# A change to a kernel

A Trainium2 kernel in Tile. Each change is traced through the code before it is run; then its result is given, and at the end why.

## The inputs

From the reference program:

~~~python
D_MODEL = 1024
BATCH = 1
SEQ = 256
DEPTH = 1
MIX_WIDTH = D_MODEL
MLA_WIDTH = MIX_WIDTH // 2
RET_WIDTH = MIX_WIDTH - MLA_WIDTH
MLA_HEADS = 4
MLA_NOPE_DIM = 128
MLA_ROPE_DIM = 64
MLA_QK_DIM = MLA_NOPE_DIM + MLA_ROPE_DIM
MLA_V_DIM = MLA_WIDTH // MLA_HEADS
MLA_Q_RANK = 256
MLA_KV_RANK = 128
Q_BLOCK = 128
RET_HEADS = 4
RET_HEAD_DIM = RET_WIDTH // RET_HEADS
RET_CHUNK = 128
MEM_TOKENS = 256
CROSS_HEADS = 4
CROSS_HEAD_DIM = D_MODEL // CROSS_HEADS
N_GROUPS = 4
EXPERTS_PER_GROUP = 8
N_EXPERTS = N_GROUPS * EXPERTS_PER_GROUP
TOP_K = 2
EXPERT_FF = 256
ROPE_BASE = 10000.0
EPS = 1e-6
NEG_INF = -1e30
IN_SPLITS = (MLA_Q_RANK, MLA_KV_RANK, MLA_ROPE_DIM, RET_WIDTH, RET_WIDTH, RET_WIDTH, RET_WIDTH)
IN_COLS = sum(IN_SPLITS)
DEPTH_2 = 2
HEAD_DIM = 64
FOX_HEADS = 8
FOX_WIDTH = FOX_HEADS * HEAD_DIM
POOL_GROUPS = 4
POOL_WINDOWS = (2, 4, 8, 16)
POOL_WIDTH = D_MODEL - FOX_WIDTH
POOL_GROUP_DIM = POOL_WIDTH // POOL_GROUPS
RWKV_HEADS = D_MODEL // HEAD_DIM
def setup_inputs(seed=0):
    out = dict(first_inputs(seed))
    for name, value in second_inputs(seed + 1).items():
        if name != "x":
            out[name + "_2"] = value
    return out
def setup_inputs(seed=0):
    import zlib
    import numpy as np
    out = dict(_drawn_inputs(seed))
    spreads = {}
    factors = {'mla_q_norm_g': 7.082,
     'mla_kv_norm_g': 8.0,
     'mla_q_qk_g': 8.0,
     'mla_k_qk_g': 8.0,
     'ret_gn_g': 13.815,
     'cross_norm_g': 8.0,
     'mem_norm_g': 4.01,
     'cross_q_qk_g': 4.271,
     'cross_k_qk_g': 4.673,
     'hy_f_bias_2': 21.808,
     'hy_q_gain_2': 118.944,
     'hy_k_gain_2': 123.4,
     'rw_k_k_2': 200.0,
     'rw_ln_b_2': 200.0,
     'moe_norm_g': 8.0,
     'router_b_group': 8.0,
     'router_b_expert': 8.0,
     'ffn_norm_2': 3.246,
     'hy_pool_scale_2': 33.063,
     'rw_w0_2': 3.654,
     'rw_w1_2': 8.0,
     'rw_w2_2': 8.0,
     'rw_a0_2': 2.776,
     'rw_a1_2': 3.354,
     'rw_a2_2': 3.321,
     'rw_k_a_2': 20.662,
     'rw_r_k_2': 2.979,
     'rw_ln_w_2': 44.842}
    for name, (base, spread) in spreads.items():
        noise = np.random.default_rng([zlib.crc32(name.encode()), seed]).standard_normal(out[name].shape)
        drawn = base * np.exp(spread * noise) if base else spread * noise
        out[name] = __import__('jax').numpy.asarray(drawn.astype(out[name].dtype))
    for name, factor in factors.items():
        out[name] = (out[name] * factor).astype(out[name].dtype)
    return out
~~~

## The kernel

This version passes the check below. Parts that the changes do not touch are left out, as marked.

~~~python
import math
from contextlib import ExitStack
from itertools import chain
import numpy as np
import concourse.bass as bass
import concourse.tile as tile
from concourse import mybir
F32 = mybir.dt.float32
F32R = mybir.dt.float32r
I32 = mybir.dt.int32
AF = mybir.ActivationFunctionType
ALU = mybir.AluOpType
AX = mybir.AxisListType
PSUM = bass.MemoryType.PSUM
P = 128
# ... lines 16 to 22 left out
def make_consts():
# ... lines 24 to 37 left out
    c["incl"] = np.concatenate([(i[:, None] <= i[None, :]), np.ones((P, P))], axis=1).astype(f32)
    c["sel8"] = np.repeat(np.eye(8), P, axis=1).astype(f32)
    pool = []
    tt = np.arange(T)
# ... lines 42 to 58 left out
    c["sel"] = np.stack([i < 64, i >= 64], axis=1).astype(f32)
# ... lines 60 to 74 left out
ROWS = {
# ... lines 76 to 78 left out
    "rowD": ("hy_q_gain_2", "hy_k_gain_2", "hy_f_bias_2"),
    "rowF": ("rw_ln_w_2", "rw_ln_b_2"),
}
def pack(inp):
    r = {"cols": np.concatenate([np.asarray(inp[n]).reshape(-1, P).T for n, _ in COLS], axis=1)}
# ... lines 84 to 111 left out
class Norm:
    def __init__(self, b, x, gain, pool=None, tag="f"):
        self.b, self.x, self.gain = b, x, gain
        self.f = Feat(b, 8, tag, b.nf, pool)
        self.ss = b.small.tile([P, 2, 2], F32, name=b.nm("nss"))
    def half(self, c):
        b = self.b
        for i in range(2 * c, 2 * c + 2):
# ... lines 120 to 123 left out
            for k in range(2):
# ... lines 125 to 127 left out
                ins = b.nc.scalar.activation(f1, src, AF.Copy, scale=g)
                b.stt(f2, src, g, f1.bitcast(F32), ALU.mult, ALU.subtract)
        self.last = ins.ins
        with b.tc.issue_after(self.last):
            for t in range(2):
                b.act(b.junk()[:, :512], self.x[t][:, c * 512 : c * 512 + 512], AF.Square, accum_out=self.ss[:, t, c : c + 1])
    def factors(self):
        b = self.b
        s = b.t([P, 2], "ssn", 2)
        b.tt(s, self.ss[:, :, 0], self.ss[:, :, 1], ALU.add)
        r = b.rstd(s, 1.0 / D, EPS, b.small.tile([P, 2], F32, name=b.nm("rx")))
        return [r[:, t : t + 1] for t in range(2)]
    def head_eps(self):
        b = self.b
        s = b.t([P, 2], "ssn", 2)
        b.tt(s, self.ss[:, :, 0], self.ss[:, :, 1], ALU.add)
        e = b.small.tile([P, 2], F32, name=b.nm("he"))
        b.ts(e, s, EPS / D, EPS * EPS, ALU.mult, ALU.add)
        return [e[:, t : t + 1] for t in range(2)]
class Block:
    def __init__(self, ctx, tc, I, C, out, dbg=None, phases="ABCDEFG"):
        self.ctx, self.tc, self.nc, self.I, self.C, self.out = ctx, tc, tc.nc, I, C, out
# ... lines 150 to 154 left out
        self.small = e(tc.tile_pool(name="small", bufs=1))
# ... lines 156 to 163 left out
        if "A" in phases or "B" in phases:
            with tc.tile_pool(name="pM", bufs=1, reuse_waits="tile") as self.pm:
# ... lines 166 to 170 left out
                if "B" in phases:
                    if "C" in phases:
# ... lines 173 to 180 left out
        if "C" in phases:
# ... lines 182 to 214 left out
    def nm(self, s="t"):
        self.n += 1
        return f"{s}_{self.n}"
    def t(self, shape, tag, bufs=1, dt=F32):
        pool = self.small if shape[-1] * (shape[1] if len(shape) > 2 else 1) <= 32 else self.side or self.pp
        return pool.tile(list(shape), dt, tag=tag, bufs=bufs, name=self.nm(tag))
    def s2(self, n, p=P):
        return self.pp.tile([P, 512], F32, tag="s2", bufs=self.n2, name=self.nm("s2"))[:p, :n]
    def s4(self, n, p=P):
        return self.pp.tile([P, 1024], F32, tag="s4", bufs=self.n4, name=self.nm("s4"))[:p, :n]
# ... lines 225 to 227 left out
        return self.pb.tile([P, 512], F32, tag="ps", name=self.nm("ps"))[:p, :w]
# ... lines 229 to 243 left out
    def act(self, out, in_, func=AF.Copy, **kw):
        self.nc.scalar.activation(out, in_, func, **kw)
    def tt(self, out, a, b, op):
        self.nc.vector.tensor_tensor(out, a, b, op)
    def stt(self, out, a, s, b, op0=ALU.mult, op1=ALU.mult):
        self.nc.vector.scalar_tensor_tensor(out, a, s, b, op0, op1)
    def ts(self, out, a, s1, s2=None, op0=ALU.mult, op1=None):
        if op1 is None:
            self.nc.vector.tensor_scalar(out, a, s1, None, op0)
        else:
            self.nc.vector.tensor_scalar(out, a, s1, s2, op0, op1)
    def rstd(self, ssq, scale, eps, r=None):
        n = ssq.shape[1]
        v = self.t([P, 16], "rs_v", 4)[:, :n]
        self.ts(v, ssq, scale, eps, ALU.mult, ALU.add)
# ... lines 259 to 272 left out
    def split_to(self, a, b, src):
        self.nc.scalar.copy(a, src)
        self.tt(b, src, a.bitcast(F32), ALU.subtract)
    def vec_b(self, ap, n, tag="vb", bufs=1):
        v = self.pp.tile([P, n], F32, tag=tag, bufs=bufs, name=self.nm(tag))
        self.nc.gpsimd.dma_start(v, ap.partition_broadcast(P))
        return v
# ... lines 280 to 298 left out
    def lin_tm_g(self, f, w, c0, ncol, nk, evac, ts=(0, 1)):
        ps = {t: self.psa(ncol) for t in ts}
        step = min(nk, CW // ncol)
        for k0 in range(0, nk, step):
            kk = min(step, nk - k0)
            w12 = self.wsplit(self.wchunk(w, k0, kk, c0, ncol))
            for k in range(kk):
                for t in ts:
# ... lines 307 to 313 left out
            if k0 + step >= nk:
                for late in [evac(t, ps[t]) for t in ts]:
# ... lines 316 to 318 left out
    def lin_tm(self, *a):
        for _ in self.lin_tm_g(*a):
# ... lines 321 to 323 left out
    def fill(self, n):
        for _ in range(n):
            if next(self.fill_it, self) is self:
# ... lines 327 to 332 left out
    def consts(self):
        nc = self.nc
        base = self.cp.tile([P, 352], F32, name="base")
        nc.scalar.dma_start(base, self.C["base"])
# ... lines 337 to 354 left out
    def to_fm(self, src, nk, f, t, k0=0):
        for b in range(0, nk, 4):
# ... lines 357 to 360 left out
            pv = ps.rearrange("p (k c) -> p k c", k=m)
            self.split_to(*f.blk(k0 + b, m, t * P, (t + 1) * P), pv)
    def new_f(self, nk=8, tag="f", bufs=None):
        return Feat(self, nk, tag, bufs or self.nf)
    def norm_diag(self, x):
        out = []
        for t in range(2):
            ss = self.t([P, 1], "ss", 4)
            self.act(self.junk(), x[t], AF.Square, accum_out=ss)
            r = self.rstd(ss, 1.0 / D, EPS)
            dg = self.t([P, P], "diag", 2)
            self.ts(dg, self.ident, r)
# ... lines 373 to 379 left out
    def spread(self, rs):
        ps = self.psb(T)
        for t in range(2):
            dg = self.t([P, P], "diag", 2)
            self.nc.gpsimd.tensor_tensor(dg, self.ident, rs[t].broadcast_to([P, P]), ALU.mult)
# ... lines 385 to 388 left out
    def ssq_heads(self, src, H, W):
        ss = self.t([P, 16], "ssh", 4)[:, :H]
        if H == 2:
            for h in range(2):
                self.act(self.junk()[:, :W], src[:, h, :], AF.Square, accum_out=ss[:, h : h + 1])
            return ss
        sq = self.s2(512).rearrange("p (h w) -> p h w", h=H)
        self.act(sq, src, AF.Square)
        self.nc.vector.tensor_reduce(ss, sq, AX.X, ALU.add)
        return ss
    def rope_tables(self, rx):
# ... lines 400 to 407 left out
        for t in range(2):
            self.ts(ang[:, t, :], inv, posf[:, t : t + 1])
        kk = self.s2(2 * n).rearrange("p (t n) -> p t n", t=2)
        self.ts(kk, ang, 1.0 / (2 * math.pi))
        magic = 12582912.0
        self.ts(kk, kk, magic, op0=ALU.add)
        self.ts(kk, kk, magic, op0=ALU.subtract)
# ... lines 415 to 420 left out
        self.ts(ang, ang, lim, -lim, ALU.min, ALU.max)
# ... lines 422 to 426 left out
        self.ts(cos, cos, -2.0, 1.0, ALU.mult, ALU.add)
        for tab in (sin, cos):
            for t in range(2):
                nc.gpsimd.tensor_tensor(tab[:, t, 32:], tab[:, t, 32:], rx[t].broadcast_to([P, 64]), ALU.mult)
        self.sin, self.cos = sin, cos
    def rope(self, out, x, t, half, H, off):
        c = self.cos[:, t, off : off + half].unsqueeze(1).broadcast_to([P, H, half])
        s = self.sin[:, t, off : off + half].unsqueeze(1).broadcast_to([P, H, half])
# ... lines 435 to 443 left out
    def softmax(self, ps, n, H, scale, diag=None):
        if diag is None:
            src = ps
        else:
# ... lines 448 to 450 left out
            cb = self.k["causal"].unsqueeze(1).broadcast_to([P, H, P])
# ... lines 452 to 456 left out
        self.ts(nm, mx, -scale)
        p = self.s2(H * n).rearrange("p (h n) -> p h n", h=H)
        sm = self.t([P, 8], "sm", 4)[:, :H]
        for h in range(H):
            self.act(p[:, h, :], src[:, h, :], AF.Exp, bias=nm[:, h : h + 1], scale=scale, accum_out=sm[:, h : h + 1])
        rc = self.t([P, 8], "rc", 4)[:, :H]
        self.nc.vector.reciprocal(rc, sm)
        for h in range(H):
            self.ts(p[:, h, :], p[:, h, :], rc[:, h : h + 1])
        return p
    def phase_a(self, x, with_memory):
        nc, I = self.nc, self.I
        rows = self.vec_b(I["rowA"], 1280, "rowA")
        gq, gkv, gqq, gkk, gg = (rows[:, a:b] for a, b in ((0, 256), (256, 384), (384, 576), (576, 768), (768, 1280)))
        f, rx, _ = self.norm_fm([x[:, 0, :], x[:, 1, :]], self.col["attn_norm_g"])
        self.rope_tables(rx)
        dm = self.t([P, 1024], "retd", 1)
        nc.gpsimd.dma_start(dm, self.C["ret"])
        W = I["w_in"][0]
# ... lines 476 to 479 left out
        for t in range(2):
            ss = self.t([P, 2], "ss", 4)
            sq = self.junk()
            self.act(sq[:, :256], cb[:, t, :256], AF.Square, accum_out=ss[:, 0:1], scale=1.0 / 16)
            self.act(sq[:, 256:384], cb[:, t, 256:384], AF.Square, accum_out=ss[:, 1:2], scale=128.0 ** -0.5)
            r = self.rstd(ss, 1.0, EPS)
            cn = self.t([P, 384], "cn", 2)
            self.stt(cn[:, :256], cb[:, t, :256], r[:, 0:1], gq)
# ... lines 488 to 525 left out
    def junk(self):
        return self.s2(512).bitcast(mybir.dt.bfloat16)
    def lin_res(self, f, w, x, after=None, ts=(0, 1)):
# ... lines 529 to 533 left out
        for c in range(2):
            self.lin_tm(f, w, 512 * c, 512, 8, res(c), ts)
# ... lines 536 to 538 left out
    def mla(self, cb, fc, gq, gk):
        nc, I = self.nc, self.I
# ... lines 541 to 547 left out
        for t in range(2):
            pe = cb[:, t, 384:448]
            sp = self.t([P, 1], "ss", 4)
            self.act(self.junk()[:, :64], pe, AF.Square, accum_out=sp)
            pg = self.t([P, 64], "pg", 2)
            self.tt(pg, pe, gk[:, 128:], ALU.mult)
            pr = self.t([P, 1, 64], "prp", 2)
            self.rope(pr, pg.unsqueeze(1), t, 32, 1, 0)
# ... lines 556 to 569 left out
        def q_evac(h0):
            def go(t, ps):
                qv = ps.rearrange("p (h w) -> p h w", h=2)
                rq = self.rstd(self.ssq_heads(qv, 2, 192), 1.0 / 192, EPS)
                def late():
                    qn = self.t([P, 384], "hn", 4).rearrange("p (h w) -> p h w", h=2)
                    for h in range(2):
                        self.stt(qn[:, h, :], qv[:, h, :], rq[:, h : h + 1], gq)
# ... lines 578 to 583 left out
        def kv_evac(h0):
            def go(t, ps):
# ... lines 586 to 589 left out
                self.ts(ssk2, ssk, sps[t], op0=ALU.add)
                rk = self.rstd(ssk2, 1.0 / 192, EPS)
                def late():
                    kn = self.t([P, 384], "hn", 4)[:, :256].rearrange("p (h w) -> p h w", h=2)
                    for h in range(2):
                        self.stt(kn[:, h, :], kvv[:, h, :P], rk[:, h : h + 1], gk[:, :P])
                    kr = self.t([P, 128], "hr", 4).rearrange("p (h w) -> p h w", h=2)
                    for h in range(2):
                        self.ts(kr[:, h, :], prs[t][:, 0, :], rk[:, h : h + 1])
# ... lines 599 to 616 left out
        def scores(t, h0):
            n = P * (t + 1)
            pv = self.psb(2 * n).rearrange("p (h n) -> p h n", h=2)
            qs = slice(t * P, (t + 1) * P)
            for j in range(2):
                h = h0 + 2 * j
                r = slice(h % 2 * 64, h % 2 * 64 + 64)
                self.mm(pv[:, j, :], qTn[:, h, qs], kTn[:, h, :n], True, False)
                self.mm(pv[:, j, :], qTr[r, h // 2, qs], kTr[r, h // 2, :n], False, True)
            return self.softmax(pv, n, 2, scale, t * P)
# ... lines 627 to 645 left out
    def units(self, scores, turn, us, n, after=None):
# ... lines 647 to 669 left out
        ps = self.psb(512)
# ... lines 671 to 690 left out
    def head_norm(self, dst, gain, c, todo, he):
        def go(t, ps):
            pv = ps.rearrange("p (h w) -> p h w", h=2)
            r = self.rstd(self.ssq_heads(pv, 2, 256), 1.0 / 256, he()[t])
            def late():
                n = self.t([P, 512], "rr", 4)
                for h in range(2):
                    self.stt(n[:, h * 256 : (h + 1) * 256], pv[:, h, :], r[:, h : h + 1], gain)
# ... lines 699 to 708 left out
    def memory(self):
        nc, I = self.nc, self.I
        m = self.pm.tile([P, 2, D], F32, name="mem")
        nc.gpsimd.dma_start(m, I["mem"][0].rearrange("(t p) d -> p t d", p=P))
        rows = self.pm.tile([P, 512], F32, name="rowB")
        nc.gpsimd.dma_start(rows, I["rowB"].partition_broadcast(P))
        gk, self.gcq = rows[:, :256], rows[:, 256:]
        self.ckT = self.pm.tile([P, 8, T], F32, name="ckT")
        self.cv = m
        W = I["cross_w_kv"][0]
        todo = []
        box = {}
        class Lazy:
            def k(_, *a):
# ... lines 723 to 727 left out
        key = lambda c: self.lin_tm_g(f, W, 512 * c, 512, 8, self.head_norm(self.ckT, gk, c, todo, lambda: box["e"]))
        return [self.do(norm), key(0), key(1), self.do(self.turn_heads, todo), val(0), val(1)]
    def phase_b(self, x):
        nc, I = self.nc, self.I
        self.fillers(*self.rest)
        self.fill(2)
        f, _, he = self.norm_fm([x[:, 0, :], x[:, 1, :]], self.col["cross_norm_g"], self.po, "o")
# ... lines 735 to 743 left out
        def scores(t, h0):
            qs = slice(t * P, (t + 1) * P)
            pv = self.psb(512).rearrange("p (h n) -> p h n", h=2)
            for j in range(2):
                for k in range(2):
                    self.mm(pv[:, j, :], qT[:, 2 * (h0 + j) + k, qs], self.ckT[:, 2 * (h0 + j) + k, :], k == 0, k == 1)
            return self.softmax(pv, T, 2, 256.0 ** -0.5)
# ... lines 751 to 762 left out
            for h in (2 * i, 2 * i + 1):
                po = self.psb(512)
                for d in range(2):
                    for k in range(2):
                        self.mm(po[:, d * T : (d + 1) * T], self.cv[:, k, (2 * h + d) * P : (2 * h + d + 1) * P], pT[k][:, h, :], k == 0, k == 1)
                self.split_to(*o.blk(2 * h, 2), po.rearrange("p (h c) -> p h c", h=2))
        self.units(scores, turn, [(0, 0), (1, 0), (0, 2), (1, 2)], 2, after)
        return o
    def cross_out(self, o, x, after=None):
        self.lin_res(o, self.I["cross_w_o"][0], x, after)
        self.sp = None
        self.dump("xB", x)
    we, ring, ahead = {}, (), 18
    def open_experts(self):
        self.pw_ = self.right("pW")
        self.we, self.ahead = {}, 0
        self.ring = [self.pw_.__enter__()] * 18
        self.load_experts(10)
    def load_experts(self, n):
        for i in range(self.ahead, min(self.ahead + n, 192)):
            pool = self.ring[i % (31 + NPC)]
            if pool is self.wp:
                w = pool.tile([P, CW], F32, tag="w", bufs=NRAW, name=self.nm("we"))
            else:
                w = pool.tile([P, CW], F32, tag="we", bufs=self.ring.count(pool), name=self.nm("we"))
            self.nc.sync.dma_start(w, self.I["experts"][i])
            self.we[i] = w.rearrange("p (e c) -> p e c", e=2)
        self.ahead += n
    def phase_c(self, x, o):
        nc, I = self.nc, self.I
        self.n2 = 5
        self.ring += [self.pp] * NPC
        ones = self.ones
        strict, iota = (self.pp.tile([P, n], F32, name="c_" + k) for k, n in (("strict", P), ("iota", 68)))
        wr = self.pp.tile([P, 8, 36], F32, name="wr")
        nc.gpsimd.dma_start(wr, I["router"].rearrange("(k p) c -> p k c", p=P))
        bb = self.vec_b(I["rowC"], 36, "rowC")
        for tl, k in ((strict, "strict"), (iota, "iota")):
            nc.gpsimd.dma_start(tl, self.C[k])
        gain = self.col["moe_norm_g"]
        for k in range(8):
            self.ts(wr[:, k, :], wr[:, k, :], gain[:, k : k + 1])
        xT = [self.t([P, 8, P], "xs", 2) for t in range(2)]
        ss = self.t([P, 2, 2], "ssC")
        pl = self.psb(72).rearrange("p (t e) -> p t e", t=2)
# ... lines 808 to 815 stand in the diff
                pv = ps.rearrange("p (k c) -> p k c", k=4)
# ... lines 817 to 825 stand in the diff
            self.ring += [self.pp] * 8
        else:
            with self.right("pS") as self.sp:
                self.cross_out(o, x, half)
                self.load_experts(NPC)
            self.po_.__exit__(None, None, None)
            p3 = self.right("pX")
            self.ring += [p3.__enter__()] * 8
        self.ring += [self.wp] * 5
        self.load_experts(31 + NPC - self.ahead)
        s2 = self.t([P, 2], "ssD")
        self.tt(s2, ss[:, :, 0], ss[:, :, 1], ALU.add)
        r = self.rstd(s2, 1.0 / D, EPS, self.small.tile([P, 2], F32, name="rC"))
        lg = self.pp.tile([P, 2, 36], F32, name="lg")
        self.tt(lg, pl, r.unsqueeze(2).broadcast_to([P, 2, 36]), ALU.mult)
        route = self.route(lg, bb, iota)
        A = next(route)
        pp = self.psb(64).rearrange("p (t e) -> p t e", t=2)
        self.mm(pp[:, 0, :], strict, A[:, 0, :], True, True)
        self.mm(pp[:, 1, :], strict, A[:, 1, :], True, False)
        self.mm(pp[:, 1, :], ones, A[:, 0, :], False, True)
        pos = self.pp.tile([P, 2, 32], F32, name="pos")
        self.ts(pos, A, -1e6, 1e6, ALU.mult, ALU.add)
        self.tt(pos, pos, pp, ALU.add)
        def slots(g):
            m = self.t([P, 2, 4, 32], "Pm", 2)
# ... lines 852 to 868 stand in the diff
                cnt = self.psb(32)
                with self.tc.issue_after(last.ins):
                    for t in range(2):
                        self.mm(cnt, ones, A[:, t, :], t == 0, t == 1)
                mx = self.pp.tile([P, 1], F32, name="mxc")
                nc.vector.tensor_reduce(mx, cnt, AX.X, ALU.max)
                mxi = self.pp.tile([P, 1], I32, name="mxi")
                nc.vector.tensor_copy(mxi, mx)
                most = nc.values_load(mxi[0:1, 0:1], min_val=0, max_val=T)
                with self.tc.If(most > 32):
                    self.overflow(x, r, gain, over, acc)
            es = slice(4 * g, 4 * g + 4)
            PG = self.t([P, 2, 4, 32], "PG", 2)
            for t in range(2):
                self.tt(PG[:, t], Pm[:, t], Gi[:, t, es].unsqueeze(2).broadcast_to([P, 4, 32]), ALU.mult)
            xs = self.t([P, 8, P], "xs", 2)
            for b in range(2):
                ps = self.psb(512)
                for j in range(4):
                    k = 4 * b + j
# ... lines 889 to 895 stand in the diff
                self.tr(ps[:, t * P : (t + 1) * P], PG[:, t].rearrange("p e s -> p (e s)"))
            nc.vector.tensor_copy(pT, ps)
            gu = self.psb(512)
            for k in range(8):
                w = self.expert(24 * g + 2 * k)
                for j in range(4):
                    self.mm(gu[32 * j : 32 * j + 32, :], xs[:, k, 32 * j : 32 * j + 32], w[j], k == 0, k == 7)
                self.load_experts(2)
            h = self.s2(512)
            self.act(h[:, :256], gu[:, :256], AF.Silu)
            self.tt(h[:, :256], h[:, :256], gu[:, 256:], ALU.mult)
            hT = self.t([P, 2, P], "hT", 2)
            ps = self.psb(256)
            for k in range(2):
                self.tr(ps[:, k * P : (k + 1) * P], h[:, k * P : (k + 1) * P])
            self.act(hT, ps.rearrange("p (k c) -> p k c", k=2))
            for n in range(2):
                py = self.psb(512)
                for k in range(2):
                    w = self.expert(24 * g + 16 + 4 * n + 2 * k)
                    for j in range(4):
                        self.mm(py[32 * j : 32 * j + 32, :], hT[:, k, 32 * j : 32 * j + 32], w[j], k == 0, k == 1)
                    self.load_experts(2)
                y = self.s2(512)
                self.act(y, py)
# ... lines 921 to 927 stand in the diff
                self.tt(x[:, t, sl], acc[2 * t + n], x[:, t, sl], ALU.add)
        if o is not None:
            p3.__exit__(None, None, None)
        return x
    def expert(self, i):
        w = [self.we.pop(i), self.we.pop(i + 1)]
        return [w[j // 2][:, j % 2, :] for j in range(4)]
    def overflow(self, x, r, gain, over, acc):
        nc = self.nc
        W = self.I["experts"].rearrange("(g n h) p c -> g n h p c", n=12, h=2)
        ov = over.rearrange("p t (g e) -> p t g e", e=4)
        hT = [self.t([P, 8, P], "xs", 2) for _ in range(2)]
        for t in range(2):
            dg = self.t([P, T], "pgT", 2)[:, :P]
            self.ts(dg, self.ident, r[:, t : t + 1])
            for b in range(2):
                ps = self.psb(512)
                for j in range(4):
                    self.mm(ps[:, j * P : (j + 1) * P], x[:, t, (4 * b + j) * P : (4 * b + j + 1) * P], dg, True, True)
                gb = gain[:, 4 * b : 4 * b + 4].unsqueeze(2).broadcast_to([P, 4, P])
                self.tt(hT[t][:, 4 * b : 4 * b + 4, :], ps.rearrange("p (k c) -> p k c", k=4), gb, ALU.mult)
        with self.tc.For_i(0, 8) as g:
            gd = bass.ds(g, 1)
            for e in range(4):
                col = self.t([P, 2], "ocol")
                for t in range(2):
                    nc.vector.tensor_copy(col[:, t : t + 1], ov[:, t, gd, e])
                h = self.s2(512).rearrange("p (b c) -> p b c", b=2)
                for b in range(2):
                    c0 = e % 2 * 512 + b * P
                    pg, pu = self.psb(T), self.psb(T)
                    for u, ps in enumerate((pg, pu)):
                        for k0 in (0, 4):
                            w = self.s2(512).rearrange("p (k f) -> p k f", k=4)
                            nc.sync.dma_start(w, W[gd, k0 : k0 + 4, e // 2, :, c0 + 256 * u : c0 + 256 * u + P].rearrange("g n p f -> p (g n) f"))
                            for t in range(2):
                                for k in range(4):
                                    self.mm(ps[:, t * P : (t + 1) * P], w[:, k, :], hT[t][:, k0 + k, :], k0 + k == 0 and t == 0, k0 + k == 7)
                    self.act(h[:, b, :], pg, AF.Silu)
                    self.tt(h[:, b, :], h[:, b, :], pu, ALU.mult)
                for n in range(2):
                    c0 = e % 2 * 512
                    ps = [self.psb(512) for _ in range(2)]
                    for b in range(2):
                        dn = self.s2(512)
# ... lines 973 to 975 left out
                    for t in range(2):
                        y = self.s2(512)
                        self.ts(y, ps[t], col[:, t : t + 1])
                        self.mm(acc[2 * t + n], self.ident, y, False, False)
    def route(self, lg, bb, iota):
# ... lines 981 to 983 left out
        b2 = lambda ap, n: ap.unsqueeze(2).broadcast_to([P, 2, n])
        by4 = lambda ap: ap.rearrange("p t (g e) -> p t g e", g=4)
        of4 = lambda ap: ap.unsqueeze(3).broadcast_to([P, 2, 4, 8])
        def first_max(v, n, off, nm_):
# ... lines 988 to 990 left out
            self.tt(oh, oh, iota[:, off : off + n].unsqueeze(1).broadcast_to([P, 2, n]), ALU.mult)
# ... lines 992 to 994 left out
        def softmax(v, n, nm_):
# ... lines 996 to 1000 left out
            nc.vector.reciprocal(sm, sm)
# ... lines 1002 to 1005 left out
        self.tt(gbi, gl, bb[:, :4].unsqueeze(1).broadcast_to([P, 2, 4]), ALU.add)
        gs = first_max(gbi, 4, 32, "gm")
        out = tl("gout", 2, 4)
        self.ts(out, gs, -NEG, NEG, ALU.mult, ALU.add)
        lm, sb = tl("lm", 2, 32), tl("sb", 2, 32)
        self.tt(by4(lm), by4(el), of4(out), ALU.add)
        self.tt(sb, lm, bb[:, 4:].unsqueeze(1).broadcast_to([P, 2, 32]), ALU.add)
        o1 = first_max(sb, 32, 36, "t1")
        self.stt(sb, o1, 2 * NEG, sb, ALU.mult, ALU.add)
        o2 = first_max(sb, 32, 36, "t2")
        A, G = tl("A", 2, 32), tl("G", 2, 32)
        self.tt(A, o1, o2, ALU.add)
        yield A
        gp = softmax(gl, 4, "gp")
        self.tt(gp, gp, gs, ALU.mult)
        gw = tl("gw", 2)
        red(gw, gp, AX.X, ALU.add)
        p = softmax(lm, 32, "ep")
        self.tt(G, p, A, ALU.mult)
        sm = tl("lws", 2)
        red(sm, G, AX.X, ALU.add)
        nc.vector.reciprocal(sm, sm)
        self.tt(sm, sm, gw, ALU.mult)
        self.tt(G, G, b2(sm, 32), ALU.mult)
        yield G
    def lin_fm_g(self, f, w, c0, ncol, nk, evac):
        for j in range(0, ncol, 256):
            ps = self.psa(512)
            for k0 in range(0, nk, 4):
                kk = min(4, nk - k0)
                w12 = self.wsplit(self.wchunk(w, k0, kk, c0 + j, 256))
                self.fm_acc(ps, w12, f, k0, kk, nk)
                if k0 + 4 >= nk:
                    evac(j // 256, ps)
                yield
    def lin_fm(self, *a):
        for _ in self.lin_fm_g(*a):
            pass
    def fm_acc(self, ps, w12, f, k0, kk, nk):
        for k in range(kk):
            for b in range(2):
                self.mm3(
                    ps[:, b * T : (b + 1) * T],
                    [w[:, b * P : (b + 1) * P] for w in w12[k]],
                    f.k(k0 + k),
                    k0 + k == 0 and b == 0,
                    k0 + k == nk - 1,
                )
    def phase_d(self, x, with_ffn):
        nc, I = self.nc, self.I
# ... lines 1056 to 1075 stand in the diff
        kT = self.t([P, 4, T], "kT", 1)
        todo = []
        def head_evac(dst, g):
            def go(t, ps):
                pv = ps.rearrange("p (h w) -> p h w", h=8)
                r = self.rstd(self.ssq_heads(pv, 8, 64), 1.0 / 64, he[t])
                def late():
                    n = self.t([P, 512], "hn", 4)
                    nv = n.rearrange("p (h w) -> p h w", h=8)
                    self.tt(nv, pv, r.unsqueeze(2).broadcast_to([P, 8, 64]), ALU.mult)
                    self.tt(nv, nv, g.unsqueeze(1).broadcast_to([P, 8, 64]), ALU.mult)
                    todo.append((dst, n, t, 0))
# ... lines 1088 to 1093 stand in the diff
        self.act(e, e, AF.Ln, bias=1.0)
        self.stt(lf, z, 0.0, e, ALU.min, ALU.subtract)
        pc = self.psb(T, 8)
        self.mm(pc, lf[:, 0, :], incl, True, False)
        self.mm(pc[:, P:], lf[:, 1, :], incl[:, :P], False, True)
        nct = self.t([8, T], "nct", 1)
        self.ts(nct, pc, -1.0)
        v = self.t([P, 2, 512], "v", 1)
        u = self.t([P, 2, 512], "u", 1)
        sg = self.t([P, 4, T], "sg", 1)
        o = self.new_f()
        pT = [self.t([P, 8, T], "pT0", 1), self.t([P, 8, P], "pT1", 1)]
        def pools():
            for g in range(0, 4, 2):
                pp = self.psb(512)
                for j in range(2):
                    us = [u[:, k, (g + j) * P : (g + j + 1) * P] for k in range(2)]
                    self.mm(pp[:, j * T : (j + 1) * T], us[0], band[:, g + j, :T], True, False)
                    self.mm(pp[:, j * T + P : (j + 1) * T], us[1], band[:, g + j, T:], False, True)
                pl = self.s2(512)
                self.act(pl, pp)
                pm = self.psb(512)
                for j in range(2):
                    self.mm(pm[:, j * T : (j + 1) * T], pw[:, g + j, :], pl[:, j * T : (j + 1) * T], True, True)
                for j in range(2):
                    src = pm[:, j * T : (j + 1) * T]
                    s = psc[:, g + j : g + j + 1]
                    o1, o2 = o.k(4 + g + j)
                    self.act(o1, src, AF.Copy, scale=s)
                    self.stt(o2, src, s, o1.bitcast(F32), ALU.mult, ALU.subtract)
                yield
        def sg_evac(j, ps):
            s = sg[:, 2 * j : 2 * j + 2, :]
            self.tt(s, ps.rearrange("p (b c) -> p b c", b=2), rb.unsqueeze(1).broadcast_to([P, 2, T]), ALU.mult)
        def scores(t, h0, par):
            n, H = P * (t + 1), 4 // (t + 1)
            qs = slice(t * P, (t + 1) * P)
            pv = self.psb(H * n).rearrange("p (h n) -> p h n", h=H)
            r = slice(64 * par, 64 * par + 64)
            for j in range(H):
                h = h0 + 2 * j + par
                self.mm(pv[:, j, :], qT[r, h // 2, qs], kT[r, h // 2, :n], True, False)
                self.mm(pv[:, j, :], sel[:, h * P : (h + 1) * P], nct[:, :n], False, True)
            return self.softmax(pv, n, H, 1.0, t * P)
        def turn(p, t, h0, par):
            H = 4 // (t + 1)
            hs = slice(h0 + par, h0 + 2 * H, 2)
            for kt in range(t + 1):
                pq = self.psb(H * P)
                for j in range(H):
                    self.tr(pq[:, j * P : (j + 1) * P], p[:, j, kt * P : (kt + 1) * P])
                src = pq.rearrange("p (h c) -> p h c", h=H)
                if kt == 0:
                    self.act(pT[0][:, hs, t * P : (t + 1) * P], src)
                else:
                    nc.vector.tensor_copy(pT[1][:, hs, :], src)
        self.fillers(
            self.lin_tm_g(f, W, 1024, 512, 8, lambda t, ps: self.act(v[:, t, :], ps, scale=rx[t])),
            self.lin_fm_g(f, W, 1536, 512, 8, sg_evac),
            self.lin_tm_g(f, W, 2056, 512, 8, lambda t, ps: self.act(u[:, t, :], ps, scale=rx[t])),
            pools(),
# ... lines 1155 to 1160 stand in the diff
        self.units(scores, turn, [(0, 0, 0), (0, 0, 1), (1, 0, 0), (1, 0, 1), (1, 4, 0), (1, 4, 1)], 3)
        self.fill(100)
        self.act(sg, sg, AF.Sigmoid)
        for h0 in range(0, 8, 4):
            po = self.psb(512)
            for h in range(h0, h0 + 4):
                r = slice(h % 2 * 64, h % 2 * 64 + 64)
                c = (h - h0) // 2 * T
                self.mm(po[r, c : c + T], v[:, 0, h * 64 : (h + 1) * 64], pT[0][:, h, :], True, False)
                self.mm(po[r, c + P : c + T], v[:, 1, h * 64 : (h + 1) * 64], pT[1][:, h, :], False, True)
            b = h0 // 2
            z = self.s2(512).rearrange("p (b c) -> p b c", b=2)
            self.tt(z, po.rearrange("p (b c) -> p b c", b=2), sg[:, b : b + 2, :], ALU.mult)
            self.split_to(*o.blk(b, 2), z)
        side.__exit__(None, None, None)
        self.side = None
        return self.lin_res(o, I["hy_w_out"][0], x, self.open_ffn(x, 0) if with_ffn else None)
    def phase_f(self, x, with_ffn):
        nc = self.nc
        I = {k[3:-2]: v[0] for k, v in self.I.items() if k.startswith("rw_")}
        self.n2, self.nf, self.nw, self.sw = 7, 3, 3, 512
        side_ = self.right("pFs")
        side = side_.__enter__()
        c_ = {}
        for n in ("cum", "gmask", "sel"):
            c_[n] = side.tile(list(self.C[n].shape), F32, name="c_" + n)
            nc.gpsimd.dma_start(c_[n], self.C[n])
        k8 = lambda slot, w=2048: (self.pp if slot in (0, 6) else side).tile([P, 2080], F32, tag=f"k8{slot}", bufs=1, name=self.nm("k8"))[:, :w]
        tm = lambda slot: k8(slot).rearrange("p (t d) -> p t d", t=2)
        k4 = lambda n, tag="k4", bufs=8: side.tile([P, D], F32, tag=tag, bufs=bufs, name=self.nm(n))
        k32 = lambda n: k4(n).rearrange("p (a b) -> p a b", a=32)
        fmt = lambda slot: k8(slot).rearrange("p (i c t) -> p i c t", i=8, c=4)
        sg, kkF = tm(1), fmt(5)
        mu = self.col["rw_mu_2"]
        a0c, kkc, kac, rkc = (self.col[f"rw_{n}_2"] for n in ("a0", "k_k", "k_a", "r_k"))
        hF = k8(0).rearrange("p (k c) -> p k c", k=8)
        dF = k8(6).rearrange("p (k c) -> p k c", k=8)
        dg = self.norm_diag([x[:, 0, :], x[:, 1, :]])
        for b in range(4):
            ps = self.psb(512)
            for k in range(2):
                for t in range(2):
                    self.mm(ps[:, k * T + t * P : k * T + (t + 1) * P], x[:, t, (2 * b + k) * P : (2 * b + k + 1) * P], dg[t], True, True)
            for k in range(2):
                self.act(hF[:, 2 * b + k, :], ps[:, k * T : (k + 1) * T], AF.Copy, scale=self.col["mix_norm_2"][:, 8 + 2 * b + k : 9 + 2 * b + k])
            s = slice(2 * b, 2 * b + 2)
            self.tt(dF[:, s, 1:], hF[:, s, : T - 1], hF[:, s, 1:], ALU.subtract)
            self.ts(dF[:, s, 0:1], hF[:, s, 0:1], -1.0)
# ... lines 1209 to 1217 left out
        def rows(ap, n, extra=None):
# ... lines 1219 to 1221 left out
            if extra is not None:
                nc.sync.dma_start(r[n : n + 1], extra.unsqueeze(0))
# ... lines 1224 to 1264 left out
        ws = rows(I["w2"], 64, I["w0"])
# ... lines 1266 to 1270 left out
        ws = rows(I["a2"], 64)
# ... lines 1272 to 1281 left out
        for t in range(2):
            for i in range(0, 8, 2):
# ... lines 1284 to 1286 left out
                pv = pc.rearrange("p (b c j) -> p b c j", b=2, c=2)
                for d, sc in ((ep, 1.0), (em, -1.0)):
                    self.act(d[:, i : i + 2, 2 * t : 2 * t + 2, :], pv, AF.Exp, scale=sc)
# ... lines 1290 to 1295 left out
        arx = lambda x_, sl: ar[:, sl, :, x_, :].rearrange("p i c t -> p (i c) t")
        for j in range(4):
            sl = slice(2 * j, 2 * j + 2)
            self.tt(arx(1, sl), arx(1, sl), fl(ep[:, sl, :, 1:65]), ALU.mult)
        v0 = k4("v0")
        UV = [None, None, k4("UV", "uv", 2), k4("UV", "uv", 2)]
# ... lines 1302 to 1317 left out
        sel = c_["sel"]
        bon = side.tile([P, 2, 16], F32, name="bon")
        def head_sums(src):
            ps = self.psb(8).rearrange("p (t h) -> p t h", t=2)
            for t in range(2):
                for b in range(2):
                    self.mm(ps[:, t, 2 * b : 2 * b + 2], src[:, b * T + t * P : b * T + (t + 1) * P], sel, True, True)
            return ps
        def k_evac(j, ps):
            sl = slice(2 * j, 2 * j + 2)
            sq, am, bo = self.s2(512), self.s2(512), self.s2(512)
            for b in range(2):
                i = 2 * j + b
                bs = slice(b * T, (b + 1) * T)
                self.act(sq[:, bs], ps[:, bs], AF.Square, scale=kkc[:, i : i + 1])
                self.act(kkF[:, i].rearrange("p c t -> p (c t)"), ps[:, bs], AF.Copy, scale=kkc[:, i : i + 1])
                self.ts(am[:, bs], av[:, i].rearrange("p c t -> p (c t)"), -1.0, kac[:, i : i + 1], ALU.add, ALU.mult)
            nr = self.t([P, 2, 4], "nr", 2)
            self.ts(nr, head_sums(sq), 1e-24, op0=ALU.max)
            nc.vector.reciprocal(nr, nr)
            nx = self.s2(512).rearrange("p (t h w) -> p t h w", t=2, h=4)
            self.act(nx, nr.unsqueeze(3).broadcast_to([P, 2, 4, 64]), AF.Sqrt)
# ... lines 1340 to 1343 left out
            kk = fl(kkF[:, sl])
            self.tt(kk, kk, p3(pn), ALU.mult)
            self.stt(arx(0, sl), kk, -1.0, fl(ep[:, sl, :, 0:64]), ALU.mult, ALU.mult)
            self.tt(kk, kk, fl(av[:, sl]), ALU.mult)
            self.tt(kk, kk, fl(em[:, sl, :, 1:65]), ALU.mult)
            self.stt(am, am, 1.0, ps, ALU.add, ALU.mult)
            self.tt(fl(kT[:, sl]), p3(am), fl(em[:, sl, :, 1:65]), ALU.mult)
# ... lines 1351 to 1356 left out
        gt = [self.wp.tile([P, CW], F32, tag="w", bufs=NRAW, name=self.nm("gt")) for _ in range(2)]
# ... lines 1358 to 1361 left out
        gss = [rows(I["g2"][b * P : b * P + n, :], n) for b, n in ((0, P), (1, 32))]
# ... lines 1363 to 1393 left out
        for s in range(31):
            n, m = 31 - s, s + 1
            pr = self.s2(n * m).rearrange("p (a b) -> p a b", a=n)
            self.tt(pr, Ll[:, m:, s : s + 1].broadcast_to([P, n, m]), Xl[:, s : s + 1, 0:m].broadcast_to([P, n, m]), ALU.mult)
            self.tt(Xl[:, m:, 0:m], Xl[:, m:, 0:m], pr, ALU.add)
        G = [k8(s).rearrange("p (h x) -> p h x", h=16) for s in (2, 3, 4, 0)]
        for c in range(4):
            nc.gpsimd.memset(G[c][Us(c % 2), :, 0:64], 0.0)
        def products(c):
            q = c % 2
            parts = (Ks(q), slice(0, 64)), (slice(0, P), slice(64, P))
            for hh in range(2):
                rh = slice(64 * hh, 64 * hh + 64)
                for i0 in (0, 4):
# ... lines 1408 to 1411 left out
                    for r, cs_ in parts:
                        self.act(G[c][r, 2 * i0 + hh : 2 * i0 + hh + 7 : 2, cs_], ps[r, :, cs_])
                    yield
            for r, cs_ in parts:
                m = gm[r, P * q + cs_.start : P * q + cs_.stop].unsqueeze(1)
                nc.gpsimd.tensor_tensor(G[c][r, :, cs_], G[c][r, :, cs_], m.broadcast_to([m.shape[0], 16, 64]), ALU.mult)
# ... lines 1418 to 1433 left out
        with self.tc.issue_after(last.ins):
# ... lines 1435 to 1438 left out
        X = [self.pp.tile([P, D], F32R, tag="f1", bufs=self.nf, name=self.nm("X")).bitcast(F32).rearrange("p (n t) -> p n t", n=16) for _ in range(2)]
# ... lines 1440 to 1454 left out
        gb = [[self.s2(512) for _ in range(2)] for _ in range(2)]
        pool = nc.gpsimd.tensor_tensor
        h8 = lambda ap: ap.rearrange("p (h c) -> p h c", h=8)
        for p in range(2):
            for hb in range(2):
                for q in range(2):
                    bq = bon[Ks(q), p, 8 * hb : 8 * hb + 8].unsqueeze(2).broadcast_to([64, 8, 64])
                    pool(h8(gb[p][hb][Ks(q)]), h8(UV[2 * p + q][Ks(q), hb * 512 : hb * 512 + 512]), bq, ALU.mult)
        for hb in range(2):
            sl = slice(hb * 512, (hb + 1) * 512)
            ln = [self.s2(512) for _ in range(2)]
            for n in range(2):
                nc.gpsimd.dma_start(ln[n], self.I["rowF"][n * D + hb * 512 : n * D + hb * 512 + 512].partition_broadcast(P))
            for p in range(2):
                pool(gb[p][hb], gb[p][hb], ln[1], ALU.add)
                pool(gb[p][hb], gb[p][hb], gt[p][:, sl], ALU.mult)
                pool(gt[p][:, sl], ln[0], gt[p][:, sl], ALU.mult)
# ... lines 1472 to 1474 left out
        Ss = [k4("S").rearrange("p (i v) -> p i v", i=8) for _ in range(3)]
# ... lines 1476 to 1484 left out
        for p in range(2):
            ys = [self.psa(512) for _ in range(2)]
            yss.append(ys)
            for q in range(2):
# ... lines 1489 to 1494 left out
                for hb in range(2):
                    pr = self.psb(512)
                    for h in heads[hb]:
                        self.mm(pr[Us(q), cs(h)], G[c][:, h, 0:64], UV[c][:, hs_(h)], h == 8 * hb, c == 0)
# ... lines 1499 to 1503 left out
                for hb in range(2):
# ... lines 1505 to 1507 left out
                    ins = nc.vector.tensor_copy(UV[c][Us(q), half[hb]], pu[Us(q)])
                    if c == 2:
                        after = ins.ins
                if todo:
                    outputs(*todo.pop(0))
                for hb in range(2 if c < 3 else 0):
# ... lines 1514 to 1518 left out
                    pv = pS.rearrange("p (i v) -> p i v", i=4)
                    if c:
                        self.tt(Sc[hb], pv, Sc[hb], ALU.add)
                        pv = Sc[hb]
                    self.tt(Sc[hb], pv, Dc[:, i4, c].unsqueeze(2).broadcast_to([P, 4, 64]), ALU.mult)
                    self.act(Ss[c][0:64, i4, 0:64], Sc[hb][0:64])
                    nc.vector.tensor_copy(Ss[c][64:128, i4, 64:128], Sc[hb][64:128])
                def outputs(c, q, ys, S, hb):
                    y = ys[hb][Ks(q)]
                    for h in heads[hb]:
                        self.mm(y[:, cs(h)], G[c][:, h, 64:128], UV[c][:, hs_(h)], h == 8 * hb, c == 0)
# ... lines 1530 to 1537 left out
        for p in range(2):
            for hb in range(2):
                with self.tc.issue_after(after):
# ... lines 1541 to 1543 left out
                tt(z, z, gb[p][hb], ALU.add)
                self.to_fm(z, 4, o, p, 4 * hb)
            with self.tc.issue_after(inverse.ins):
                self.lin_res(o, I["w_o"], x, go if p else None, ts=(p,))
# ... lines 1548 to 1551 left out
        pp = self.ffn_pool.__enter__()
# ... lines 1553 to 1567 left out
    def ffn(self, x, l):
        nc, I = self.nc, self.I
        self.pp, self.side, self.n2, self.nf, self.nw, self.sw = self.ffn_set
# ... lines 1571 to 1574 left out
        acc = [self.psa(512) for _ in range(4)]
        n = F // 256
        for c in range(n):
# ... lines 1578 to 1582 left out
            if c == 0:
                rb = self.spread(rx).unsqueeze(1).broadcast_to([P, 2, T])
# ... lines 1585 to 1601 left out
        for t in range(2):
            for m in range(2):
                sl = slice(m * 512, (m + 1) * 512)
                self.stt(x[:, t, sl], acc[2 * t + m], rx[t], x[:, t, sl], ALU.mult, ALU.add)
        return x
    def group_norm(self, ps, H, W, eps, engines=2, root=False):
# ... lines 1608 to 1614 left out
        if root:
            r = self.t([P, 8], "gr", 4)[:, :H]
            self.ts(r, mv[:, :, 1], eps, op0=ALU.add)
            nc.vector.reciprocal(r, r)
# ... lines 1619 to 1624 left out
        for h in range(H):
            sl = slice(h * W, (h + 1) * W)
            if h % engines:
                self.ts(y[:, sl], ps[:, sl], r[:, h : h + 1], nb[:, h : h + 1], ALU.mult, ALU.add)
            else:
                self.act(y[:, sl], ps[:, sl], AF.Identity, scale=r[:, h : h + 1], bias=nb[:, h : h + 1])
# ... lines 1631 to 1634 left out
router experts cols rowA rowB rowC rowD rowF""".split()
def kernel(**inputs):
# ... lines 1637 to 1639 left out
    arrays, I, C = {}, {}, {}
    inputs = {k: np.asarray(v) for k, v in inputs.items()}
    inputs.update(pack(inputs))
    for name in _INS:
        a = np.ascontiguousarray(inputs[name])
        arrays[f"in_{name}_dram"] = a
        I[name] = nc.dram_tensor(f"in_{name}_dram", a.shape, mybir.dt.from_np(a.dtype), kind="ExternalInput").ap()
    for name, a in make_consts().items():
        arrays[f"c_{name}_dram"] = a
        C[name] = nc.dram_tensor(f"c_{name}_dram", a.shape, mybir.dt.from_np(a.dtype), kind="ExternalInput").ap()
    out = nc.dram_tensor("out_0_dram", (1, T, D), F32, kind="ExternalOutput").ap()
    with tile.TileContext(nc, schedule_with_timeline_sim=True) as tc:
        with ExitStack() as ctx:
            Block(ctx, tc, I, C, out)
    r = run_bass_kernel_spmd(nc, [arrays], core_ids=[0])
    return r.results[0]["out_0_dram"]
~~~

## The check

Each version is built for the chip and then run in the instruction-level simulator with its race detector on. The run must end, and the outputs must be finite and agree with the reference within bounds. A version can fail by a data race, a semaphore race, a deadlock, NaN or inf, wrong values, a read of memory that it has not written, or a refusal by the build. The simulator fills memory that was never written with NaN and refuses most reads of bytes that still belong to an earlier tile. Tile gives a tile its slot at its first write; tiles of one tag take their slots in the order in which the code first writes them, while other ready work may be reordered; a deadlock over slots is found when the kernel is built.

## Change 1, to the kernel above

~~~diff
--- before.py
+++ after.py
@@ -808,8 +808,6 @@
         def half(c):
             sl = slice(c * 512, c * 512 + 512)
             for t in range(2):
-                self.act(self.junk()[:, :512], x[:, t, sl], AF.Square, accum_out=ss[:, t, c : c + 1])
-            for t in range(2):
                 ps = self.psb(512)
                 for j in range(4):
                     self.tr(ps[:, j * P : (j + 1) * P], x[:, t, (4 * c + j) * P : (4 * c + j + 1) * P])
@@ -817,9 +815,12 @@
                 if t:
                     nc.vector.tensor_copy(xT[t][:, 4 * c : 4 * c + 4, :], pv)
                 else:
-                    self.act(xT[t][:, 4 * c : 4 * c + 4, :], pv)
+                    ins = nc.scalar.copy(xT[t][:, 4 * c : 4 * c + 4, :], pv)
                 for k in range(4 * c, 4 * c + 4):
                     self.mm(pl[:, t, :], xT[t][:, k, :], wr[:, k, :], k == 0 and t == 0, k == 7)
+            with self.tc.issue_after(ins.ins):
+                for t in range(2):
+                    self.act(self.junk()[:, :512], x[:, t, sl], AF.Square, accum_out=ss[:, t, c : c + 1])
         if o is None:
             half(0)
             half(1)
@@ -852,17 +853,18 @@
             es = slice(4 * g, 4 * g + 4)
             for t in range(2):
                 self.tt(m[:, t], pos[:, t, es].unsqueeze(2).broadcast_to([P, 4, 32]), iota[:, :32].unsqueeze(1).broadcast_to([P, 4, 32]), ALU.is_equal)
-                self.ts(m[:, t], m[:, t], r[:, t : t + 1])
-            return m
-        Pm = slots(0)
-        G = next(route)
-        ri = self.t([P, 2], "ri", 1)
-        nc.vector.reciprocal(ri, r)
-        Gi = self.pp.tile([P, 2, 32], F32, name="Gi")
-        self.tt(Gi, G, ri.unsqueeze(2).broadcast_to([P, 2, 32]), ALU.mult)
-        over = self.pp.tile([P, 2, 32], F32, name="over")
-        self.ts(over, pp, 32.0, op0=ALU.is_ge)
-        self.tt(over, over, G, ALU.mult)
+                ins = nc.vector.tensor_scalar(m[:, t], m[:, t], r[:, t : t + 1], None, ALU.mult)
+            return m, ins.ins
+        Pm, ins = slots(0)
+        with self.tc.issue_after(ins):
+            G = next(route)
+            ri = self.t([P, 2], "ri", 1)
+            nc.vector.reciprocal(ri, r)
+            Gi = self.pp.tile([P, 2, 32], F32, name="Gi")
+            self.tt(Gi, G, ri.unsqueeze(2).broadcast_to([P, 2, 32]), ALU.mult)
+            over = self.pp.tile([P, 2, 32], F32, name="over")
+            self.ts(over, pp, 32.0, op0=ALU.is_ge)
+            self.tt(over, over, G, ALU.mult)
         acc = [self.psa(512) for _ in range(4)]
         for g in range(8):
             if g == 4:
@@ -889,7 +891,7 @@
                     for t in range(2):
                         self.mm(ps[:, j * P : (j + 1) * P], x[:, t, k * P : (k + 1) * P], Pm[:, t].rearrange("p e s -> p (e s)"), t == 0, t == 1)
                 gb = gain[:, 4 * b : 4 * b + 4].unsqueeze(2).broadcast_to([P, 4, P])
-                self.tt(xs[:, 4 * b : 4 * b + 4, :], ps.rearrange("p (k c) -> p k c", k=4), gb, ALU.mult)
+                got = nc.vector.tensor_tensor(xs[:, 4 * b : 4 * b + 4, :], ps.rearrange("p (k c) -> p k c", k=4), gb, ALU.mult)
             pT = self.t([P, T], "pgT", 2)
             ps = self.psb(T)
             for t in range(2):
@@ -921,7 +923,8 @@
                 for t in range(2):
                     last = self.mm(acc[2 * t + n], pT[:, t * P : (t + 1) * P], y, g == 0, g == 7)
             if g < 7:
-                Pm = slots(g + 1)
+                with self.tc.issue_after(got.ins):
+                    Pm, _ = slots(g + 1)
         for n in range(2):
             for t in range(2):
                 sl = slice(n * 512, (n + 1) * 512)
@@ -1056,20 +1059,13 @@
         I = {k[:-2]: v for k, v in I.items() if k.endswith("_2")}
         side = self.right("pDs")
         self.side = side.__enter__()
-        gq = self.vec_b(I["hy_q_gain"][0], 64, "gq", 1)
-        gk = self.vec_b(I["hy_k_gain"][0], 64, "gk", 1)
-        fb = self.vec_b(I["hy_f_bias"][0], 8, "fb", 1)
+        rows = self.t([P, 136], "rowD", 1)
+        gq, gk, fb = (rows[:, a:b] for a, b in ((0, 64), (64, 128), (128, 136)))
         sel = self.t([8, 8 * P], "sel8", 1)
-        nc.gpsimd.dma_start(sel, self.C["sel8"])
         incl = self.t([P, T], "incl", 1)
-        nc.gpsimd.dma_start(incl, self.C["incl"])
         band = self.t([P, 4, 384], "band", 1)
-        nc.gpsimd.dma_start(band, self.C["pool"].rearrange("p (g c) -> p g c", g=4))
         pw = self.t([P, 4, P], "pw", 1)
-        nc.gpsimd.dma_start(pw, I["hy_pool_w"][0].rearrange("g c d -> c g d"))
         psc = self.t([P, 4], "psc", 1)
-        nc.gpsimd.dma_start(psc, I["hy_pool_scale"][0].rearrange("(g p) -> p g", p=P), allow_slow_non_contiguous=True)
-        self.ts(gq, gq, 0.125)
         f, rx, he = self.norm_fm([x[:, 0, :], x[:, 1, :]], self.col["mix_norm_2"][:, :8])
         W = I["hy_w_in"][0]
         qT = self.t([P, 4, T], "qT", 1)
@@ -1088,6 +1084,9 @@
                 return late
             return go
         lf, z, e = (self.t([P, 2, 8], n, 1) for n in ("lf", "fz", "fe"))
+        nc.sync.dma_start(rows, self.I["rowD"].partition_broadcast(P))
+        nc.sync.dma_start(incl, self.C["incl"])
+        self.ts(gq, gq, 0.125)
         self.lin_tm(f, W, 2048, 8, 8, lambda t, ps: self.stt(z[:, t, :], ps, rx[t], fb, ALU.mult, ALU.add))
         self.act(e, z, AF.Abs)
         self.act(e, e, AF.Exp, scale=-1.0)
@@ -1155,6 +1154,10 @@
         )
         self.lin_tm(f, W, 0, 512, 8, head_evac(qT, gq))
         self.lin_tm(f, W, 512, 512, 8, head_evac(kT, gk))
+        nc.sync.dma_start(sel, self.C["sel8"])
+        nc.sync.dma_start(band, self.C["pool"].rearrange("p (g c) -> p g c", g=4))
+        nc.sync.dma_start(pw, I["hy_pool_w"][0].rearrange("g c d -> c g d"))
+        nc.sync.dma_start(psc, I["hy_pool_scale"][0].rearrange("(g p) -> p g", p=P), allow_slow_non_contiguous=True)
         rb = self.spread(rx)
         self.fill(2)
         self.turn_heads(todo)
~~~

### Trace

1. Hunks in order.
   - 808/817: in `half(c)`, the two ACT Squares (writing `junk`, tag "s2", and `ss[:, t, c]`) move behind the transposes, copies and router matmuls. The t=0 copy becomes `nc.scalar.copy`, and the Squares sit under `issue_after(ins.ins)`.
   - 852: `slots` returns `(m, ins.ins)`. `next(route)`, `ri`, `Gi` and `over` sit under `issue_after(ins)`.
   - 889: the `xs` multiply is written out and its result is kept as `got`.
   - 921: `slots(g + 1)` goes under `issue_after(got.ins)`, with the pair unpacked.
   - 1056: three `vec_b` tiles in `pp` become one `[P, 136]` tile "rowD". The constant DMAs leave the gpsimd queue.
   - 1084: sync DMAs of `rows` and `incl`, then the 0.125 scaling, before the forget-gate product.
   - 1155: sync DMAs of `sel`, `band`, `pw` and `psc` after the two head projections.

2. `half(c)`, who feeds what. For c=0: `sl` is 0:512, and t=0 and t=1 each take a `psb(512)` bank, four transposes of x columns 0 to 511, one copy into `xT[t][:, 0:4, :]`, and four matmuls into `pl[:, t, :]`. For c=1: columns 512 to 1023 and chunks 4 to 7. The matmul at `k == 0 and t == 0` still opens the `pl` group, because the order of the `self.mm` calls is unchanged. The first chunk of t=1 writes disjoint columns of a bank whose written-bits the opener cleared, so it overwrites, as the PSUM page of the Trainium skill states. Between opener and last matmul no line has been moved that touches that bank.

3. Is `ins` bound and on the right engine? It is set at t=0 in the `else` branch and survives the t=1 trip, where only `nc.vector.tensor_copy` runs. The anchor is a ScalarE instruction and both Squares are ScalarE instructions, so the edge runs copy → Square. Can it close a cycle? The copy needs the t=0 transposes, a bank and the `xT` slot. None needs a Square or its `junk` slot. `ss` is first read at `self.tt(s2, ss[:, :, 0], ss[:, :, 1], ALU.add)`, after both halves. No cycle.

4. Does the new copy compute the same thing? `self.act(..., pv)` was an `AF.Copy` activation. `nc.scalar.copy(a, src)` is the form `split_to` already uses on PSUM sources. Output and input are fp32 of shape [P, 4, P]. ScalarE may read PSUM. Its builder result must carry `.ins`: `nc.scalar.activation` and `nc.vector.tensor_copy` results are used that way in printed lines, but no printed line does so for `scalar.copy`. That is a small remaining doubt, not a finding.

5. Do the Squares still see the right x? In phase C, x is written by the cross-output residual before the callback and by the final `self.tt(x[:, t, sl], acc...)` at the end. The Squares lie between them in program order, and Tile tracks both dependences. The "s2" tag has `self.n2 = 5`. The two junk tiles are written after the half's other work, but no other s2 tile is drawn inside `half`, so their order in the tag is the code order. Closed by the body of `half`.

6. `slots`. `ins` is local to `slots`, and both trips assign it; the t=1 `tensor_scalar` is returned. The argument list `m[:, t], m[:, t], r[:, t : t + 1], None, ALU.mult` equals the one-scalar branch of `self.ts`. Both callers unpack: `Pm, ins = slots(0)` and `Pm, _ = slots(g + 1)`. Readers use `Pm[:, t]`, so no tuple reaches an operand.

7. Does the edge from `slots(0)` to the rest of routing reverse a data need? `slots(0)` reads `pos`, `iota` and `r`. `pos` comes from `A`, the generator's first yield, and `pp`. The block makes `G`, `ri`, `Gi` and `over`, none read by `slots`. The generator body runs during `next(route)`, so its instructions are traced inside the block, and only those on VectorE get the edge. ACT work in the softmax may run early or late, with data dependences intact. The `pp` bank stays held until `over` reads it. `over` waits for `slots(0)`, which needs `pp` already written and no further bank. The bank is therefore freed without help from later matmuls.

8. `got` at g=0: the loop over b leaves the b=1 multiply, on VectorE, in `got`. Then `slots(1)` follows it by program position too, so the edge points forward. `Pm` has 2 buffers: `slots(1)` takes the other slot, and `slots(2)` needs the readers of Pm(0), the `xs` matmuls and the `PG` products of g=0, all traced before. At g=3, `got` and `slots(4)` both precede the `If` met at g=4, so the edge does not cross the control block. At g=6 `slots(7)` is the last call; at g=7 nothing is drawn. No circle: `got` at g depends on Pm(g), never on Pm(g+1).

9. rowD contents. `ROWS` gives `hy_q_gain_2`, `hy_k_gain_2`, `hy_f_bias_2`; the old loads were 64, 64 and 8 wide, 136 together, matching the slices (0,64), (64,128), (128,136). "rowD" stands in the `_INS` list, so `self.I["rowD"]` exists. The local `I` holds only "_2" names, and the line rightly uses `self.I`. `pack`'s body is left out; rowA, rowB and rowF show the same one-dimensional `partition_broadcast` use.

10. Space: `self.t` sends width 136 to `self.side`, 544 bytes. The old three tiles took 256+256+32 = 544 bytes of `pp`. The side pool grows by that much and `pp` loses it. The total cannot be formed, and the growth is small.

11. First reads of the late DMAs.
    - `gq`: the scaling follows the `rows` DMA, and `head_evac(qT, gq)` follows the scaling.
    - `gk`: read first in `head_evac(kT, gk)`.
    - `fb`: read in the 2048 projection, one line after the scaling.
    - `incl`: read at `self.mm(pc, lf[:, 0, :], incl, ...)`, after its DMA.
    - `sel`: read in `scores`, under `self.units`, after its DMA.

12. Could `pools()` trace a read of `band`, `pw` or `psc` before their DMAs? `self.fillers(...)` stands before the two `lin_tm` calls, and the DMAs after them. A generator body runs only when advanced. The printed advance is `next(self.fill_it, self)` in `fill`, first called at `self.fill(2)`, after the DMAs. `lin_tm` loops over its own `lin_tm_g`; the body of that loop is left out. Even were it advancing fillers, the v, sg and u generators come first, and `sg_evac` needs `rb`, a name bound only later in the passing code. The v generator yields in weight steps of `lin_tm_g`, so `pools` is not near the front. Read order closes.

13. Are the DMAs legal on the sync queue? All are fp32 to fp32, with no cast or accumulate, so the DMA page's SWDGE-only cases do not apply. `psc` uses four single-element runs per partition, 512 in all, far below 65,535 per engine, and keeps `allow_slow_non_contiguous=True`. `pw` has 512-byte runs with partitions leading on the SBUF side. `sel` is [8, 1024] on both sides.

14. Could the queue wait in a circle? The `rows` DMA waits for bytes of earlier phases, released by earlier instructions whose own expert DMAs precede it in the code. `self.ts(gq, gq, 0.125)` waits only for that DMA. The later four DMAs write side tiles with their own tags, so no later weight chunk is needed to free them. Tile emits the waits across queues.

15. Weighing. No fault stands. The riskiest new access is the read of `band` and `psc` in `pools()`, closed by `self.fill(2)` following the four sync DMAs. Next is `ins.ins` on `scalar.copy`, then slot order under the new edges, all of which point forward. The forecast is that the version passes.

Verdict before the run: it passes the check (chance of passing: 88 in 100).

### Result

The version passed the check.

## Why change 1 passed

A near version read memory that it had not written, or went out of bounds:

~~~text
RuntimeError: Attempt to read data for sbuf tensor incl_1162_4524 (id: 990) accessed memory that's potentially conflicting with
  - we_1100_4219 (line 787, 
~~~

From that version to this one:

~~~diff
--- before.py
+++ after.py
@@ -1086,4 +1086,5 @@
         lf, z, e = (self.t([P, 2, 8], n, 1) for n in ("lf", "fz", "fe"))
         nc.sync.dma_start(rows, self.I["rowD"].partition_broadcast(P))
+        nc.sync.dma_start(incl, self.C["incl"])
         self.ts(gq, gq, 0.125)
         self.lin_tm(f, W, 2048, 8, 8, lambda t, ps: self.stt(z[:, t, :], ps, rx[t], fb, ALU.mult, ALU.add))
@@ -1155,5 +1156,4 @@
         self.lin_tm(f, W, 512, 512, 8, head_evac(kT, gk))
         nc.sync.dma_start(sel, self.C["sel8"])
-        nc.sync.dma_start(incl, self.C["incl"])
         nc.sync.dma_start(band, self.C["pool"].rearrange("p (g c) -> p g c", g=4))
         nc.sync.dma_start(pw, I["hy_pool_w"][0].rearrange("g c d -> c g d"))
~~~

The riskiest place is the move of the constant loads in `phase_d` to points after other traced work. Each tile is declared early, as in `incl = self.t([P, T], "incl", 1)`, but Tile gives it bytes only at its first write, which is now the late `nc.sync.dma_start(incl, self.C["incl"])`. The first read is `self.mm(pc, lf[:, 0, :], incl, True, False)`, traced after the forget-gate `self.lin_tm(f, W, 2048, 8, 8, ...)` and before the two head projections. In this version the `incl` DMA stands just after the `rows` DMA, ahead of that read.

In the near version the DMA stood after `self.lin_tm(f, W, 512, 512, 8, head_evac(kT, gk))`, so the matmul was traced with no write of `incl` before it. The message fits: a read of `incl_1162_4524` met bytes that still conflict with `we_1100_4219`, an expert weight tile. That the failing read is the `pc` matmul is likely; the message does not print the instruction.

The other five tiles keep the same rule. `gq`, `gk` and `fb` are read after the `rows` DMA; `sel` is read in `scores`, and `band`, `pw`, `psc` in `pools()`, which is reached through `self.fill` after their DMAs.

On a chip. No chip run of this version is shown, and a pass in the simulator leaves that open.

The trace in hindsight. The forecast was right. Step 11 decided it: it put the `incl` DMA before the `pc` matmul, exactly the line that separates the two versions, though step 15 ranked `band` and `psc` riskier. Step 8 is true in what it says of g=3 but leaves out g=4: there the `If` comes before `got`, and `slots(5)` follows both, so no edge crosses there either. Step 14 is false in "The later four DMAs write side tiles with their own tags": `psc` is `[P, 4]`, and `t` sends a tile of at most 32 elements per partition to `self.small`, so only `sel`, `band` and `pw` are side tiles; its tag is still its own, and the verdict does not change. Step 12 leans on left-out bodies of `lin_tm` and `fill`. The result settles the doubts over `ins.ins` on `scalar.copy`, the contents of "rowD" and the slot order under the new edges, for this build.

To carry over. When a tile's load is moved later in a Tile kernel, list every traced read of that tile and check that the load still comes first in the code; declaring the tile early gives it no bytes.
